# A change to a kernel

A Trainium2 kernel in Tile. Each change is traced through the code before it is run; then its result is given, and at the end why.

## The inputs

From the reference program:

~~~python
D_MODEL = 1024
BATCH = 1
SEQ = 256
DEPTH = 2
GRID_W = 64
CTX_LEN = 256
N_MIXERS = 3
N_POOL_LAYERS = len(range(0, DEPTH, N_MIXERS))
N_DIFF_LAYERS = len(range(1, DEPTH, N_MIXERS))
N_NAT_LAYERS = len(range(2, DEPTH, N_MIXERS))
D_FF = ((8 * D_MODEL // 3 + 255) // 256) * 256
N_MOD = 9
POOL_WINDOWS = (2, 4, 8, 16)
POOL_GROUPS = len(POOL_WINDOWS)
POOL_GW = D_MODEL // POOL_GROUPS
DIFF_HEADS = 8
DIFF_HD = D_MODEL // DIFF_HEADS // 2
NAT_HEADS = 16
NAT_HD = D_MODEL // NAT_HEADS
NAT_WIN_ROWS = 8
NAT_WIN_COLS = 16
ROPE_THETA = 10000.0
Q_BLOCK = 128
NORM_EPS = 1e-6
HEAD_DIM = 64
N_A_LAYERS = DEPTH // 2
N_B_LAYERS = DEPTH - N_A_LAYERS
MEM_LEN = 256
MEM_HEADS = 4
MEM_W = MEM_HEADS * HEAD_DIM
RWKV_HEADS = (D_MODEL - MEM_W) // HEAD_DIM
RWKV_W = RWKV_HEADS * HEAD_DIM
DECAY_LORA = 64
AAA_LORA = 64
GATE_LORA = 128
RWKV_SHIFT_W = 3 * RWKV_W + DECAY_LORA + AAA_LORA + GATE_LORA
A_IN_W = RWKV_SHIFT_W + MEM_W
DIL_GROUP_HEADS = 4
BLOCK = 128
def setup_inputs(seed=0):
    out = dict(first_inputs(seed))
    for name, value in second_inputs(seed + 1).items():
        if name != "x":
            out[name + "_2"] = value
    return out
def setup_inputs(seed=0):
    import zlib
    import numpy as np
    out = dict(_drawn_inputs(seed))
    spreads = {}
    factors = {'ffn_pre_norm_2': 4.526,
     'mix_norm_2': 3.098,
     'ffn_post_norm_2': 5.571,
     'mem_norm_2': 8.0,
     'mem_q_norm_2': 8.0,
     'mem_k_norm_2': 8.0,
     'a_w_up_2': 4.593,
     'a_a0_2': 3.288,
     'a_kk_scale_2': 51.008,
     'a_k_a_2': 5.88,
     'a_lnx_g_2': 26.386,
     'a_lnx_b_2': 53.551,
     'b_q_norm_2': 8.0,
     'kv_norm_2': 8.0,
     'kv_k_norm_2': 8.0,
     'rel_bias_2': 12.093}
    for name, (base, spread) in spreads.items():
        noise = np.random.default_rng([zlib.crc32(name.encode()), seed]).standard_normal(out[name].shape)
        drawn = base * np.exp(spread * noise) if base else spread * noise
        out[name] = __import__('jax').numpy.asarray(drawn.astype(out[name].dtype))
    for name, factor in factors.items():
        out[name] = (out[name] * factor).astype(out[name].dtype)
    return out
~~~

## The kernel

This version passes the check below. Parts that the changes do not touch are left out, as marked.

~~~python
import math
from contextlib import ExitStack
import concourse.bass as bass
import concourse.tile as tile
from concourse import mybir
from concourse._compat import with_exitstack
F32 = mybir.dt.float32
F32R = mybir.dt.float32r
I32 = mybir.dt.int32
U8 = mybir.dt.uint8
AF = mybir.ActivationFunctionType
ALU = mybir.AluOpType
AX = mybir.AxisListType
PSUM = bass.MemoryType.PSUM
DRAM = bass.MemoryType.DRAM
D = 1024
NC = 8
T = 256
FF = 2816
HALF = 11
EPS = 1e-6
LNX_EPS = 64e-5
LAM_INIT = 0.8 - 0.6 * math.exp(-0.3)
CONSTS = {1: [("perm", 128), ("cos", 256), ("sin", 256)],
          2: [("blk", 128), ("blk2", 2), ("smask", 256), ("gmask", 128), ("xmask", 128), ("eye", 64), ("hsel", 128)]}
NCONST = {i: sum(w for _, w in c) for i, c in CONSTS.items()}
MAGIC = 0x5F3759DF
# ... lines 28 to 34 stand in the diff
        self.drp = self.pool("drp", 1, space=DRAM)
        self.rawp, self.whp, self.wlp = self.pool("rawp", 2), self.pool("whp", 3), self.pool("wlp", 3)
        nc = self.nc
        self.ones = self.cst.tile([128, 128], F32, name="ones")
        nc.vector.memset(self.ones, 1.0)
        self.magic = self.cst.tile([128, 1], I32, name="magic")
# ... lines 41 to 57 stand in the diff
        o = 0
        for n, w in CONSTS[i]:
            setattr(self, n, t[:, o:o + w])
            o += w
        if i == 2:
            self.levels = self.page(U8, name="levels", n=12 * 128, role="lv")
            for j in range(3):
                p = self.page(name="lvf", role="x")
                self.nc.sync.dma_start(out=p, in_=self.a["levels"][:, j * 512:j * 512 + 512])
                self.nc.scalar.copy(out=self.levels[:, j * 512:j * 512 + 512], in_=p)
    def load_first(self):
# ... lines 69 to 71 left out
        self.ident = self.cst.tile([128, 128], F32, name="ident")
        nc.sync.dma_start(out=self.ident, in_=self.a["ident"])
    def page(self, dt=F32, name="pg", n=512, role=None):
        role = role or ("g" if n > 272 else "hp")
        return self.pages[role].tile([128, n], dt, tag=role, name=name)
    def bank(self, name, role="s", n=512):
        pool, tag = self.banks[role]
        return pool.tile([128, n], F32, tag=tag, name=name)
    def mm(self, name):
        return self.bank(name, "m")
    def ms(self, name):
        return self.bank(name, "s")
    def sm(self, shape, name="sm", tag=None):
        return self.smp.tile(shape, F32, tag=tag or name, name=name)
    def wblk(self, src, n):
        nc = self.nc
        raw = self.rawp.tile([128, 2048], F32, tag="raw", name="raw")
        nc.sync.dma_start(out=raw[:, :n], in_=src)
        hi = self.whp.tile([128, 2048], F32R, tag="hi", name="whi")
        lo = self.wlp.tile([128, 2048], F32R, tag="lo", name="wlo")
        h = n // 2
        for s in (slice(0, h), slice(h, n)):
            nc.scalar.copy(out=hi[:, s], in_=raw[:, s])
            nc.vector.tensor_sub(lo[:, s], raw[:, s], hi[:, s].bitcast(F32))
        return hi, lo
    def mac3(self, out, wh, wl, xh, xl, start, stop):
        mmul = self.nc.tensor.matmul
        mmul(out, lhsT=wh, rhs=xh, start=start, stop=False)
        mmul(out, lhsT=wh, rhs=xl, start=False, stop=False)
        mmul(out, lhsT=wl, rhs=xh, start=False, stop=stop)
    def split(self, hi, lo, x):
        self.nc.scalar.copy(out=hi, in_=x)
        self.nc.vector.tensor_sub(lo, x, hi.bitcast(F32))
# ... lines 105 to 107 left out
    def rsqrt(self, out, v, n, tag="rs"):
        nc = self.nc
        y = self.sm([128, n], tag + "_y")
        u = self.sm([128, n], tag + "_u")
        vi, yi = v.bitcast(I32), y.bitcast(I32)
        nc.vector.tensor_scalar(out=yi, in0=vi, scalar1=1, scalar2=None, op0=ALU.logical_shift_right)
        nc.vector.tensor_sub(yi, self.magic.to_broadcast([128, n]), yi)
        for i in range(3):
# ... lines 116 to 118 left out
            nc.vector.scalar_tensor_tensor(out=o, in0=u, scalar=1.5, in1=y, op0=ALU.add, op1=ALU.mult)
    def stats(self, x, bc=True):
        nc = self.nc
        acc = self.page(name="acc", n=256, role="st")
        for k in range(NC):
            if k == 0:
                nc.scalar.square(out=acc, in_=x[k])
            else:
                q = self.page(name="sq", n=256, role="st")
                nc.scalar.square(out=q, in_=x[k])
                nc.vector.tensor_add(acc, acc, q)
        ps = self.ms("ssp")
        for t in range(2):
            nc.tensor.matmul(ps[:, t:t + 1], lhsT=acc[:, t * 128:(t + 1) * 128], rhs=self.ones[:, 0:1], start=True, stop=True)
        v = self.sm([128, 2], "st_v")
        nc.vector.tensor_scalar(out=v, in0=ps[:, 0:2], scalar1=1.0 / D, scalar2=EPS, op0=ALU.mult, op1=ALU.add)
        r = self.sm([128, 2], "st_r")
        self.rsqrt(r, v, 2)
        if not bc:
            return r, None
        dg = self.page(name="dg", n=256, role="st")
        for t in range(2):
            nc.vector.tensor_scalar(out=dg[:, t * 128:(t + 1) * 128], in0=self.ident, scalar1=r[:, t:t + 1], scalar2=None, op0=ALU.mult)
        pb = self.ms("rbp")
        nc.tensor.matmul(pb[:, 0:T], lhsT=self.ones, rhs=dg, start=True, stop=True)
        rb = self.page(name="rb", n=256, role="st")
        nc.scalar.copy(out=rb, in_=pb[:, 0:T])
        return r, rb
# ... lines 147 to 159 left out
        for g, ps in ((0, pg), (1, pu)):
# ... lines 161 to 166 left out
        nc.scalar.copy(out=gh[:, sl], in_=sg[:, :n])
        nc.vector.tensor_sub(gl[:, sl], sg[:, :n], gh[:, sl].bitcast(F32))
    def ffn_first(self, s, x, w_in, w_out, gm, streams, post, lead=2, tail=2, fill=(), early=0):
# ... lines 170 to 172 left out
        parts = [slice(c, c + T) for c in streams]
# ... lines 174 to 221 left out
    def ada_setup(self):
# ... lines 223 to 225 left out
        self.sc = self.cst.tile([128, NC, 32], F32, name="sc")
# ... lines 227 to 229 left out
    def ada_steps(self, l, r, pools=()):
# ... lines 231 to 233 left out
        def step(k):
# ... lines 235 to 240 left out
                nc.tensor.matmul(box["ps"][32 * j:32 * j + 32, :], lhsT=self.sc[:, k, :], rhs=raw[:, j * 512:(j + 1) * 512],
                                 start=k == 0, stop=k == NC - 1, tile_position=(0, 32 * j))
            if k == NC - 1:
# ... lines 244 to 246 left out
                pt = self.ms("adt")
# ... lines 248 to 255 left out
    def vec(self, name, i=0, n=1):
        o = VEC[name] + i
        return self.vecs[:, o:o + n]
# ... lines 259 to 296 left out
    def diff_attention(self, s, xh, xl, norm1, wqkv, wo, gate):
# ... lines 298 to 300 left out
        dl = self.vec("diff_lam", 0, 4)
# ... lines 302 to 312 left out
        def rope(out, ps):
            x = self.page(name="rx", n=256, role="qt")
            nc.scalar.copy(out=x, in_=ps)
            pr = self.mm("prot")
# ... lines 317 to 321 left out
        def fm(ps, w, e, sl):
            for k in range(NC):
                c = slice(k * 256 + e * 128, k * 256 + e * 128 + 128)
                self.mac3(ps, w[0][:, c], w[1][:, c], xh[k][:, sl], xl[k][:, sl], k == 0, k == NC - 1)
# ... lines 326 to 331 left out
        for b in range(4):
            q, kt, v = {}, {}, {}
            wk = self.wblk(wqkv[4 + b], 2048)
            wq = self.wblk(wqkv[b], 2048)
# ... lines 336 to 361 left out
            po = self.bank("po", "a")
            l = self.sm([128, 4, 2], "al")
            for e in range(2):
                for t in range(2):
                    n = e * 2 + t
                    mx = self.sm([128, 2], "amx")
                    ex = []
                    for j in range(2):
                        ps = self.bank("psc", "a")
                        pr = slice(64 * j, 64 * j + 64)
# ... lines 372 to 382 left out
                    pt = self.bank("pat", "a")
# ... lines 384 to 390 left out
            ss = self.sm([128, 4], "ass")
# ... lines 392 to 405 left out
            pt = self.bank("pot", "a")
# ... lines 407 to 420 left out
    def first_block(self, s, loads):
# ... lines 422 to 427 left out
        st = {}
# ... lines 429 to 443 left out
        def parts():
            return [self.page(F32R, "xh", role="x") for _ in range(NC)], [self.page(F32R, "xl", role="x") for _ in range(NC)]
        def post(i):
            st[i] = self.stats([t[i] for t in s])
        for l in range(2):
# ... lines 449 to 469 left out
            else:
                x = parts()
                norm = mod_norm(1, 1, 3, x, "A11")
                norm(0)
                self.stage("att", dict(a=4), oh=8, pr=8, at=6, qt=8, hp=5)
# ... lines 475 to 477 left out
                x = parts()
                self.ffn_first(s, (mod_norm(1, 2, 6, x, "A12"), *x), w_in(1, 1), w_out(1, 1), (1, 8), (0,), post)
        for k in range(NC):
            nc.vector.scalar_tensor_tensor(out=s[k][0], in0=s[k][0], scalar=self.vec("final_g", k), in1=st[0][1], op0=ALU.mult, op1=ALU.mult)
    def gained(self, s, gain):
        out = []
        for k in range(NC):
            p = self.page(F32R, "xg", role="x")
            self.scaled_split(p[:, 0:T], p[:, T:2 * T], s[k], gain(k))
            out.append((p[:, 0:T], p[:, T:2 * T]))
        return out
    def fm(self, ps, w, e, x, n=NC, wc=256):
        for k in range(n):
            c = slice(k * wc + e * 128, k * wc + e * 128 + 128)
            self.mac3(ps, w[0][:, c], w[1][:, c], *x[k], k == 0, k == n - 1)
    def tm(self, ps, w, t, x):
        for k in range(NC):
            c = slice(k * 256, k * 256 + 256)
            xt = [q[:, t * 128:t * 128 + 128] for q in x[k]]
            self.mac3(ps, *xt, w[0][:, c], w[1][:, c], k == 0, k == NC - 1)
    def ffn_second(self, s, gain, w_in, w_out, before=None):
        nc = self.nc
        x = self.gained(s, gain)
        rb = self.stats(s)[1]
        g = []
        for j in range(2 * HALF):
            w = self.wblk(w_in[j], 2048)
            pg, pu = self.mm("pg_"), self.bank("pu_", "f")
            self.fm(pg[:, :T], w, 0, x)
            self.fm(pu[:, :T], w, 1, x)
# ... lines 508 to 513 left out
            g.append((p[:, 0:T], p[:, T:2 * T]))
            self.split(*g[j], m)
        for d in range(NC):
            ps = self.mm("py")
            for half in range(2):
                w = self.wblk(w_out[half * NC + d], HALF * 128)
                for k in range(HALF):
                    c = slice(k * 128, k * 128 + 128)
                    self.mac3(ps[:, :T], w[0][:, c], w[1][:, c], *g[half * HALF + k], half == 0 and k == 0, half == 1 and k == HALF - 1)
            nc.vector.scalar_tensor_tensor(out=s[d], in0=ps[:, :T], scalar=0.5, in1=s[d], op0=ALU.mult, op1=ALU.add)
    def head_kv(self, x, r, w, nb, role):
        nc = self.nc
        ks, vs = [], []
        for b in range(2 * nb):
            wb = self.wblk(w[b], 2048)
            ps = self.mm("pkv")
# ... lines 530 to 534 left out
            if b >= nb:
                vs.append(o)
                continue
            sq = self.page(name="kvs")
            nc.scalar.square(out=sq, in_=o)
            ss = self.sm([128, 8], "kss")
            nc.vector.reduce_sum(ss, sq.rearrange("p (h d) -> p h d", d=64), axis=AX.X)
            nc.vector.tensor_scalar(out=ss, in0=ss, scalar1=1.0 / 64, scalar2=EPS, op0=ALU.mult, op1=ALU.add)
            self.rsqrt(ss, ss, 8, "rh")
            nc.vector.tensor_tensor(out=o.rearrange("p (h d) -> p h d", d=64), in0=o.rearrange("p (h d) -> p h d", d=64),
                                    in1=ss.rearrange("p (h o) -> p h o", o=1).to_broadcast([128, 8, 64]), op=ALU.mult)
            pt = self.ms("pkt")
            for e in range(2):
                for t in range(2):
                    nc.tensor.transpose(pt[:, e * T + t * 128:e * T + t * 128 + 128], o[:, t * T + e * 128:t * T + e * 128 + 128], self.ident)
            kt = self.page(name="kvt", role=role)
# ... lines 551 to 561 stand in the diff
        return q
    def query_scale(self, ss, r, n, name):
        nc = self.nc
        v = self.sm([128, 2, n], name + "v")
        f = v.rearrange("p t n -> p (t n)")
        if r is None:
            nc.vector.tensor_scalar(out=v, in0=ss, scalar1=1.0 / 64, scalar2=EPS, op0=ALU.mult, op1=ALU.add)
            self.rsqrt(f, f, 2 * n, name)
            nc.vector.tensor_scalar(out=f, in0=f, scalar1=0.125, scalar2=None, op0=ALU.mult)
            return v
        rr = self.sm([128, 2], "qrr")
        nc.vector.tensor_tensor(out=rr, in0=r, in1=r, op=ALU.mult)
        for t in range(2):
            nc.vector.tensor_scalar(out=v[:, t, :], in0=ss[:, t, :], scalar1=rr[:, t:t + 1], scalar2=1.0 / 64, op0=ALU.mult, op1=ALU.mult)
        nc.vector.tensor_scalar(out=v, in0=v, scalar1=EPS, scalar2=None, op0=ALU.add)
        self.rsqrt(f, f, 2 * n, name)
        for t in range(2):
            nc.vector.tensor_scalar(out=v[:, t, :], in0=v[:, t, :], scalar1=r[:, t:t + 1], scalar2=0.125, op0=ALU.mult, op1=ALU.mult)
        return v
    def attend_out(self, po, l, out, role):
        nc = self.nc
        rl = self.sm([128, 8], "rl")
        nc.vector.reciprocal(rl, l)
        o = self.page(name="ao", role=role)
        nc.vector.tensor_tensor(out=o.rearrange("p (h d) -> p h d", d=64), in0=po.rearrange("p (h d) -> p h d", d=64),
                                in1=rl.rearrange("p (h o) -> p h o", o=1).to_broadcast([128, 8, 64]), op=ALU.mult)
        pt = self.ms("aot")
        for e in range(2):
            for t in range(2):
                nc.tensor.transpose(pt[:, e * T + t * 128:e * T + t * 128 + 128], o[:, t * T + e * 128:t * T + e * 128 + 128], self.ident)
        for e in range(2):
            self.split(*out[e], pt[:, e * T:e * T + T])
    def mem_attention(self, q, sc, kv, out, role, bank):
        nc = self.nc
        kt, v = kv[0][0], kv[1][0]
        po = self.ms("mpo")
        l = self.sm([128, 8], "ml")
        for h in range(4):
            pr = slice(64 * (h % 2), 64 * (h % 2) + 64)
            ps = self.bank("mps", bank)
            for t in range(2):
                nc.tensor.matmul(ps[:, t * T:t * T + T], lhsT=q[h // 2][pr, t * 128:t * 128 + 128], rhs=kt[pr, (h // 2) * T:(h // 2) * T + T], start=True, stop=True)
            mx = self.sm([128, 2], "mmx")
            nc.vector.reduce_max(mx, ps.rearrange("p (t k) -> p t k", t=2), axis=AX.X)
            nc.vector.scalar_tensor_tensor(out=mx, in0=mx, scalar=-1.0, in1=sc[:, :, h], op0=ALU.mult, op1=ALU.mult)
            ex = self.page(name="mex", role=role)
            for t in range(2):
                nc.scalar.activation(out=ex[:, t * T:t * T + T], in_=ps[:, t * T:t * T + T], func=AF.Exp, bias=mx[:, t:t + 1], scale=sc[:, t, h:h + 1], accum_out=l[:, t * 4 + h:t * 4 + h + 1])
            pt = self.bank("mpt", bank)
            for m in range(2):
                for t in range(2):
                    nc.tensor.transpose(pt[:, m * T + t * 128:m * T + t * 128 + 128], ex[:, t * T + m * 128:t * T + m * 128 + 128], self.ident)
            et = self.page(name="met", role=role)
            nc.scalar.copy(out=et, in_=pt)
            for t in range(2):
                o = po[:, (t * 4 + h) * 64:(t * 4 + h) * 64 + 64]
                for m in range(2):
                    nc.tensor.matmul(o, lhsT=et[:, m * T + t * 128:m * T + t * 128 + 128], rhs=v[:, m * T + h * 64:m * T + h * 64 + 64], start=m == 0, stop=m == 1)
        self.attend_out(po, l, out, role)
    def project_out(self, s, w, y, n):
        nc = self.nc
        for b in range(4):
            wb = self.wblk(w[b], n * 256)
            for e in range(2):
                ps = self.mm("pwo")
                self.fm(ps[:, :T], wb, e, y, n)
                d = 2 * b + e
                nc.vector.tensor_tensor(out=s[d], in0=ps[:, :T], in1=s[d], op=ALU.add)
    def rwkv_mix(self, s, kv):
        nc, a = self.nc, self.a
        def parts(n):
            p = [self.page(F32R, "ym", role="x") for _ in range(n)]
            return [(t[:, 0:T], t[:, T:2 * T]) for t in p]
        rb = self.stats(s)[1]
        x = []
        for k in range(NC):
            h = self.page(name="h", n=256)
            nc.vector.scalar_tensor_tensor(out=h, in0=s[k], scalar=self.vec("mix_norm", k), in1=rb, op0=ALU.mult, op1=ALU.mult)
            p = self.page(F32R, "xg", role="x")
            x.append((p[:, 0:T], p[:, T:2 * T]))
            self.split(*x[k], h)
        lora = [self.page(name="lora", role="lora") for _ in range(3)]
# ... lines 644 to 694 left out
        wq = self.wblk(w_in[10], 2048)
        ssq = self.ms("ssq")
        sq3 = ssq[:, 0:8].rearrange("p (t n) -> p t n", t=2)
        gain = self.query_gain("mem_q_norm", "mem_k_norm", 0)
        qz = [self.query(project(20 + e, wq)[:, :T], gain, sq3, e, "pj") for e in range(2)]
        sc = self.query_scale(sq3, None, 4, "mq")
        ym = parts(2)
# ... lines 702 to 706 left out
    def rwkv_pair(self, c, k0, r0, v0, wa, gl, wa0, up, bd, ar, y):
        nc = self.nc
        mm = nc.tensor.matmul
# ... lines 710 to 712 left out
        tmp = lambda name, n=256, role="tm": self.page(name=name, n=n, role=role)
        hp = lambda name, role: v4(tmp(name, 256, role))
        wide = lambda name, role: v4(tmp(name, 512, role))
        bc = lambda m, w=64: m.rearrange("p (o i) -> p o i", o=1).to_broadcast([128, 4, w])
# ... lines 717 to 723 left out
        sq = tmp("ksq")
        nc.scalar.square(out=sq, in_=kk)
        ks = self.ms("ssk")
# ... lines 727 to 731 left out
        pt = self.ms("rnt")
# ... lines 733 to 735 left out
        nc.scalar.copy(out=rt[0:2, :], in_=pt[0:2, 0:T])
# ... lines 737 to 742 left out
        cs, aa = sg[:, 0:T], sg[:, T:2 * T]
# ... lines 744 to 779 left out
        X, TQ, QT = wide("X", "xq"), wide("TQ", "tq"), wide("QT", "xq")
        tt(out=X, in0=v4(px), in1=bc(self.xmask, 128), op=ALU.mult)
        nc.scalar.copy(out=TQ, in_=bc(self.ident, 128))
        nc.scalar.copy(out=QT, in_=bc(self.ident, 128))
# ... lines 784 to 788 left out
        n1, bt, m2, n2, kt, vt = (hp(n, "sc") for n in ("n1", "bt", "m2", "n2", "kt", "vt"))
        tt(out=q4(n1), in0=rb, in1=g4(1), op=ALU.mult)
        nc.scalar.copy(out=q4(bt), in_=tb)
# ... lines 792 to 794 left out
        nc.scalar.copy(out=q4(kt), in_=tk)
# ... lines 796 to 799 left out
        nc.scalar.copy(out=vt, in_=v4(pv[:, 0:T]))
# ... lines 801 to 806 left out
        for lv in range(1, 6):
# ... lines 808 to 823 left out
        pw, py = self.bank("pw", "cw"), self.bank("py", "cy")
        W, U, Y, S = (lambda n, p=p, o=o: p[:, o + n * 64:o + n * 64 + 64] for p in (pw, py) for o in (0, T))
        TT = lambda h, n: TQ[h, n, h]
        yt, ysum = hp("yt", "yt"), self.sm([128, 4], "ysu")
        sm = lambda name, n=4: self.sm([128, n], name)
        st = None
        for n in range(4):
            for h in H:
                if st is not None:
                    mm(W(n)[h], lhsT=A(h, n), rhs=st[h], start=True, stop=False)
                mm(W(n)[h], lhsT=M2(h, n), rhs=V(h, n), start=st is None, stop=True)
            w = self.sm([128, 64], "rw")
            nc.vector.tensor_copy(w, W(n))
            for h in H:
                mm(U(n)[h], lhsT=TT(h, n), rhs=w[h], start=True, stop=True)
            u = self.sm([128, 64], "ru")
            nc.vector.tensor_copy(u, U(n))
            if n < 3:
                for h in H:
                    mm(S(n)[h], lhsT=BT(h, n), rhs=u[h], start=True, stop=False)
                    mm(S(n)[h], lhsT=KT(h, n), rhs=V(h, n), start=False, stop=True)
                ns = self.sm([128, 64], "rs")
                if st is None:
                    nc.vector.tensor_scalar(out=ns, in0=S(n), scalar1=pc[:, n:n + 1], scalar2=None, op0=ALU.mult)
                else:
                    sp = self.sm([128, 64], "rsp")
                    nc.scalar.mul(out=sp, in_=st, mul=pc[:, n:n + 1])
                    stt(out=ns, in0=S(n), scalar=pc[:, n:n + 1], in1=sp, op0=ALU.mult, op1=ALU.add)
            for h in H:
                mm(Y(n)[h], lhsT=N1(h, n), rhs=u[h], start=True, stop=False)
                if st is not None:
                    mm(Y(n)[h], lhsT=R(h, n), rhs=st[h], start=False, stop=False)
                mm(Y(n)[h], lhsT=N2(h, n), rhs=V(h, n), start=False, stop=True)
            nc.scalar.activation(out=yt[:, n], in_=Y(n), func=AF.Identity, accum_out=ysum[:, n:n + 1])
            st = ns
        mean, var = sm("ymn"), sm("yvr")
        nc.vector.tensor_scalar(out=mean, in0=ysum, scalar1=-1.0 / 64, scalar2=None, op0=ALU.mult)
        sq = hp("ysq", "yt")
        for n in range(4):
            nc.scalar.activation(out=sq[:, n], in_=yt[:, n], func=AF.Square, bias=mean[:, n:n + 1], accum_out=var[:, n:n + 1])
        nc.vector.tensor_scalar(out=var, in0=var, scalar1=1.0 / 64, scalar2=LNX_EPS, op0=ALU.mult, op1=ALU.add)
        self.rsqrt(var, var, 4, "rv")
        for n in range(4):
            nc.vector.tensor_scalar(out=yt[:, n], in0=yt[:, n], scalar1=mean[:, n:n + 1], scalar2=var[:, n:n + 1], op0=ALU.add, op1=ALU.mult)
        pf = self.bank("pyf", "cy")
        for n in range(4):
            for h in H:
                mm(pf[h, n * 64:n * 64 + 64], lhsT=yt[h, n, :], rhs=self.ident[h, h], start=True, stop=True)
        mm(pf[:, T:2 * T], lhsT=up(6 + c), rhs=gl, start=True, stop=True)
        o = self.page(name="yo", n=256, role="y")
        nc.scalar.activation(out=o, in_=pf[:, 0:T], func=AF.Identity, scale=self.vec("a_lnx_g", c), bias=self.vec("a_lnx_b", c))
        tt(out=o, in0=o, in1=bv, op=ALU.add)
        tt(out=o, in0=o, in1=pf[:, T:2 * T], op=ALU.mult)
        y[c] = o
    def memory_kv(self, l):
        nc = self.nc
        ms = [self.page(name="mem") for _ in range(4)]
        for i in range(4):
            nc.sync.dma_start(out=ms[i], in_=self.a["mem"][:, 2 * i:2 * i + 2, :])
        mk = [ms[k // 2][:, (k % 2) * T:(k % 2) * T + T] for k in range(NC)]
        x = self.gained(mk, lambda k: self.vec("mem_norm", l * 8 + k))
        r, _ = self.stats(mk, bc=False)
        return self.head_kv(x, r, self.a["mem_w_kv"][l], 1, "mkv")
    def query_gain(self, q, k, l):
        g = self.sm([128, 1], "qg")
        self.nc.vector.tensor_tensor(out=g, in0=self.vec(q, l), in1=self.vec(k, l), op=ALU.mult)
        return g
    def shared_kv(self, s):
        x = self.gained(s, lambda k: self.vec("kv_norm", k))
        r, _ = self.stats(s, bc=False)
        return self.head_kv(x, r, self.a["kv_w"], 3, "dkv")
    def bias_setup(self):
# ... lines 896 to 898 left out
        rel = self.sm([32, 12], "rel")
        ok = self.page(name="okm", n=384)
        ng = self.page(name="ngm", n=384)
        nc.sync.dma_start(out=oh[0:32, :], in_=a["onehot"])
        nc.sync.dma_start(out=rel, in_=a["rel_bias"])
        nc.sync.dma_start(out=ok[0:12, 0:L], in_=a["okm"])
        nc.sync.dma_start(out=ng[0:12, 0:L], in_=a["ngm"])
        ps = self.ms("pbias")
        nc.tensor.matmul(ps[0:12, 0:384], lhsT=rel, rhs=oh[0:32, 0:384], start=True, stop=True)
        nc.vector.tensor_tensor(out=ok[0:12, 0:L], in0=ps[0:12, 0:L], in1=ok[0:12, 0:L], op=ALU.mult)
# ... lines 909 to 969 stand in the diff
            p = [self.page(F32R, "ym", role=role) for _ in range(n)]
            return [(t[:, 0:T], t[:, T:2 * T]) for t in p]
# ... lines 972 to 978 stand in the diff
        pre(0)
# ... lines 980 to 999 stand in the diff
    NV += _w
@with_exitstack
def model_kernel(ctx, tc, a, out):
    nc = tc.nc
    with tc.manual_schedule(engines={mybir.EngineType.SP}):
        c = Core(ctx, tc, a)
# ... lines 1006 to 1012 stand in the diff
        s = [t[0] for t in s]
        c.second_block(s)
        for k in range(NC):
            nc.sync.dma_start(out=out[:, k, :], in_=s[k])
        c.close()
def _layout(i):
    import numpy as np
    def cols(v):
        return np.ascontiguousarray(v.reshape(-1, 128).T)
    def blocks(w, n=256):
        k, m = w.shape
        return np.ascontiguousarray(w.reshape(k // 128, 128, m // n, n).transpose(2, 1, 0, 3).reshape(m // n, 128, -1))
    def pairs(w):
        return np.ascontiguousarray(w.reshape(8, 128, 2, 22, 128).transpose(3, 1, 0, 2, 4).reshape(22, 128, 2048))
    def halves(w):
        return np.ascontiguousarray(w.reshape(2, 11, 128, 8, 128).transpose(0, 3, 2, 1, 4).reshape(16, 128, 1408))
    def fmaj(x):
        return np.ascontiguousarray(x.reshape(256, 8, 128).transpose(2, 1, 0))
    i = {k: np.asarray(v) for k, v in i.items()}
    z64 = np.zeros((64, 4), np.float32)
    dup = lambda v: np.ascontiguousarray(np.concatenate([v, v], axis=-1).reshape(-1, 128).T)
    v = {"diff_lam": np.concatenate([i["diff_lam"][0].T, z64])}
    for n in ("norm_g", "ada_b", "pool_scale", "final_g", "diff_subln_g"):
        v[n] = cols(i[n])
    for n in ("ffn_pre_norm", "mix_norm", "ffn_post_norm", "mem_norm", "kv_norm", "a_shift_mu", "a_w0", "a_a0",
# ... lines 1038 to 1041 left out
    o = {"vecs": np.ascontiguousarray(np.concatenate([v[n] for n, _ in VECS], axis=1))}
    o["x"], o["ctx"], o["mem"] = fmaj(i["x"]), fmaj(i["ctx"]), fmaj(i["mem_2"])
    o["cc"] = np.ascontiguousarray(np.stack([i["c"].reshape(8, 128), i["c_ctx"].reshape(8, 128)], axis=2).transpose(1, 0, 2))
    o["ada_w"] = np.ascontiguousarray(i["ada_w"])
    o["ffn_w_in"] = np.stack([pairs(w) for w in i["ffn_w_in"].reshape(4, 1024, 5632)])
    o["ffn_w_out"] = np.stack([halves(w) for w in i["ffn_w_out"].reshape(4, 2816, 1024)])
    for n in ("pre", "post"):
        o[n + "_w_in"] = np.stack([pairs(w) for w in i[f"ffn_{n}_w_in_2"]])
        o[n + "_w_out"] = np.stack([halves(w) for w in i[f"ffn_{n}_w_out_2"]])
    o["pool_w"] = np.ascontiguousarray(i["pool_w"][0].reshape(4, 2, 128, 256).transpose(2, 0, 1, 3).reshape(128, 2048))
# ... lines 1052 to 1058 stand in the diff
def _constants():
    import numpy as np
    f = np.float32
    o = {}
    c = {}
    o["ident"] = np.eye(128, dtype=f)
    p = np.arange(128)
    c["blk"] = (p[:, None] // 64 == p[None] // 64).astype(f)
    c["blk2"] = (p[:, None] // 64 == np.arange(2)[None]).astype(f)
# ... lines 1068 to 1080 left out
    c["smask"] = np.repeat((t % 64 != 0).astype(f)[None], 128, axis=0)
    s, u = np.arange(64)[:, None], np.arange(64)[None]
    two = lambda m: np.concatenate([m, m]).astype(f)
    c["gmask"] = np.concatenate([two(s < u), two(s <= u)], axis=1)
# ... lines 1085 to 1087 left out
    o["levels"] = np.ascontiguousarray(np.concatenate([m.T for m in low] + low, axis=1).astype(f))
# ... lines 1089 to 1092 left out
    for k, names in CONSTS.items():
        o[f"consts{k}"] = np.ascontiguousarray(np.concatenate([c[n] for n, _ in names], axis=1))
    bands = []
    for w in (2, 4, 8, 16):
        lo, hi = np.clip(t - w // 2, 0, 255), np.clip(t - w // 2 + w - 1, 0, 255)
        m = np.where((t[:, None] >= lo) & (t[:, None] <= hi), f(1) / (hi - lo + 1).astype(f), f(0)) - np.eye(256, dtype=f)
        bands.append(m.reshape(2, 128, 256).transpose(1, 0, 2).reshape(128, 512))
    o["band"] = np.ascontiguousarray(np.concatenate(bands, axis=1).astype(f))
# ... lines 1101 to 1105 left out
    ok = np.stack([(dist >= 0) & (dist % n == 0) & (dist // n <= 128) for n in (1, 4, 16) for _ in range(4)])
# ... lines 1107 to 1109 left out
def kernel(**inputs):
# ... lines 1111 to 1121 left out
    return _np.ascontiguousarray(got.transpose(2, 1, 0).reshape(1, T, D))
~~~

## The check

Each version is built for the chip and then run in the instruction-level simulator with its race detector on. The run must end, and the outputs must be finite and agree with the reference within bounds. A version can fail by a data race, a semaphore race, a deadlock, NaN or inf, wrong values, a read of memory that it has not written, or a refusal by the build. The simulator fills memory that was never written with NaN and refuses most reads of bytes that still belong to an earlier tile. Tile gives a tile its slot at its first write; tiles of one tag take their slots in the order in which the code first writes them, while other ready work may be reordered; a deadlock over slots is found when the kernel is built. The race detector takes semaphore waits and drains, with what follows from them, as order. Queue order serves between TensorE's matmuls and transposes, except in the row-tile case below; on another engine it does not order a compute instruction's write after an earlier compute instruction's read, whatever the distance. It also counts as data races, when nothing orders them, two engines on one PSUM bank and 32-partition quadrant, reads included; two matmuls from different row tiles of one tiling mode into one bank and quadrant; and two Pool instructions in which different Q7 cores both read or both write the same 16 partitions, the cores being counted from each operand's start partition. A wait on an engine's compute instruction covers its earlier compute instructions. Most reads of SBUF or PSUM bytes last written under another tensor's name are refused, padding included.

## Change 1, to the kernel above

~~~diff
--- before.py
+++ after.py
@@ -28,7 +28,7 @@
 class Core:
     def __init__(self, ctx, tc, a):
         self.tc, self.nc, self.a = tc, tc.nc, a
-        self.ctx, self.scopes, self.pages, self.banks = ctx, [None, None], {}, {}
+        self.ctx, self.scopes, self.pages, self.banks = ctx, [None] * 3, {}, {}
         self.cst = self.pool("cst", 1)
         self.res = self.pool("res", 1)
         self.smp = self.pool("smp", 2)
@@ -41,17 +41,18 @@
         nc.vector.memset(self.magic, MAGIC)
     def pool(self, name, bufs, ctx=None, **k):
         return (ctx or self.ctx).enter_context(self.tc.tile_pool(name=name, bufs=bufs, **k))
-    def stage(self, name, banks, base=False, **bufs):
-        for n in (1, 0) if base else (1,):
+    def stage(self, name, banks, level=2, **bufs):
+        for n in range(2, level - 1, -1):
             if self.scopes[n] is not None:
                 self.scopes[n].close()
                 self.scopes[n] = None
-        sc = self.scopes[0 if base else 1] = ExitStack()
+        sc = self.scopes[level] = ExitStack()
         self.pages.update({r: self.pool(r + name, b, sc) for r, b in bufs.items()})
         self.banks.update({r: (self.pool("m" + r + name, b, sc, space=PSUM), r) for r, b in banks.items()})
     def close(self):
-        for n in (1, 0):
-            self.scopes[n].close()
+        for n in range(2, -1, -1):
+            if self.scopes[n] is not None:
+                self.scopes[n].close()
     def load_consts(self, i):
         t = self.page(name="consts", n=NCONST[i], role="cs")
         self.nc.sync.dma_start(out=t, in_=self.a[f"consts{i}"])
@@ -551,11 +552,11 @@
             nc.scalar.copy(out=kt, in_=pt)
             ks.append(kt)
         return ks, vs
-    def query(self, ps, gain, ss, i, role):
+    def query(self, ps, gain, ss, i, role, tmp=None):
         nc = self.nc
         q = self.page(name="qz", n=256, role=role)
         nc.scalar.mul(out=q, in_=ps, mul=gain)
-        sq = self.page(name="qs", n=256)
+        sq = self.page(name="qs", n=256, role=tmp)
         nc.scalar.square(out=sq, in_=ps)
         for t in range(2):
             nc.tensor.matmul(ss[:, t, 2 * i:2 * i + 2], lhsT=sq[:, t * 128:t * 128 + 128], rhs=self.blk2, start=True, stop=True)
@@ -909,61 +910,124 @@
         nc.vector.tensor_tensor(out=ok[0:12, 0:L], in0=ok[0:12, 0:L], in1=ng[0:12, 0:L], op=ALU.add)
         self.skew = self.drp.tile([12, 128, L], F32, name="skew")
         nc.sync.dma_start(out=self.skew, in_=ok[0:12, 0:L].rearrange("p (o l) -> p o l", o=1).to_broadcast([12, 128, L]))
-    def dil_mix(self, s, kv, mkv, y):
+    def bias_pages(self):
+        flat = self.skew.rearrange("h c l -> (h c l)")
+        bt = [self.page(name="bt", n=768, role="bt") for _ in range(4)]
+        for h in range(12):
+            o = h * 128 * 383 + 127
+            src = flat[o:o + 128 * 382].rearrange("(p c) -> p c", c=382)[:, 0:T]
+            self.nc.sync.dma_start(out=bt[h % 4][:, h // 4 * T:h // 4 * T + T], in_=src)
+        return bt
+    def dil_mix(self, s, kv, mkv, bt, x, r):
         nc, a = self.nc, self.a
-        x = self.gained(s, lambda k: self.vec("mix_norm", 8 + k))
-        r, _ = self.stats(s, bc=False)
-        ssq = self.ms("ssd")
-        s3 = ssq[:, 0:32].rearrange("p (t n) -> p t n", t=2)
         gd = self.query_gain("b_q_norm", "kv_k_norm", 0)
         gm = self.query_gain("mem_q_norm", "mem_k_norm", 1)
-        q = []
-        for b in range(4):
-            w = self.wblk(a["b_w_q"][b], 2048)
-            for e in range(2):
+        q, sc = {}, {}
+        def queries(chunks, gain):
+            n = len(chunks)
+            v = self.sm([128, 2, 2 * n], f"dqv{chunks[0]}")
+            for i, c in enumerate(chunks):
+                b, e = divmod(QORDER.index(c), 2)
+                if e == 0:
+                    wq[0] = self.wblk(a["b_w_q"][b], 2048)
                 ps = self.mm("pbq")
-                self.fm(ps[:, :T], w, e, x)
-                q.append(self.query(ps[:, :T], gd if b < 3 else gm, s3, 2 * b + e, "q"))
-        sc = self.query_scale(s3, r, 16, "dq")
-        po = self.ms("dpo")
-        l = self.sm([128, 8], "dl")
-        flat = self.skew.rearrange("h c l -> (h c l)")
-        for hh in range(4):
-            bt = [self.page(name="bt", n=256, role="bt") for _ in range(3)]
-            for g in range(3):
-                h = 4 * g + hh
-                o = h * 128 * 383 + 127
-                src = flat[o:o + 128 * 382].rearrange("(p c) -> p c", c=382)[:, 0:256]
-                nc.sync.dma_start(out=bt[g], in_=src)
+                self.fm(ps[:, :T], wq[0], e, x)
+                ss = ps[:, T:T + 4].rearrange("p (t h) -> p t h", t=2)
+                q[c] = self.query(ps[:, :T], gain, ss, 0, "q", "qs")
+                nc.vector.tensor_copy(v[:, :, 2 * i:2 * i + 2], ss)
+            w = self.query_scale(v, r, 2 * n, f"dq{chunks[0]}")
+            for i, c in enumerate(chunks):
+                sc[c] = w[:, :, 2 * i:2 * i + 2]
+        wq = [None]
+        def out(p, po, l, y):
+            rl = self.sm([128, 4], "rl")
+            nc.vector.reciprocal(rl, l)
+            o = self.page(name="ao", n=256, role="ao")
+            nc.vector.tensor_tensor(out=o.rearrange("p (t h d) -> p h t d", h=2, d=64), in0=po[:, 0:T].rearrange("p (h t d) -> p h t d", t=2, d=64),
+                                    in1=rl.rearrange("p (h t o) -> p h t o", t=2, o=1).to_broadcast([128, 2, 2, 64]), op=ALU.mult)
+            pt = self.bank("aot", "pt", 1024)
+            for t in range(2):
+                nc.tensor.transpose(pt[:, t * 128:t * 128 + 128], o[:, t * 128:t * 128 + 128], self.ident)
+            self.split(*y, pt[:, 0:T])
+        def dilated(p, y):
+            po = self.bank("dpo", "po")
+            l = self.sm([128, 4], "dl")
             for t in range(2):
                 n = 128 * (t + 1)
-                ex = [self.page(name="dx", n=256, role="dx") for _ in range(3)]
-                mx = self.sm([128, 3], "dmx")
+                ps = self.bank("dps", "d", 1536)
                 for g in range(3):
-                    c, pr = g * 2 + hh // 2, slice(64 * (hh % 2), 64 * (hh % 2) + 64)
-                    ps = self.bank("dps", "f")
-                    nc.tensor.matmul(ps[:, 0:n], lhsT=q[c][pr, t * 128:t * 128 + 128], rhs=kv[0][g][pr, (hh // 2) * T:(hh // 2) * T + n], start=True, stop=True)
-                    h = 4 * g + hh
-                    nc.vector.scalar_tensor_tensor(out=ex[g][:, 0:n], in0=ps[:, 0:n], scalar=sc[:, t, h:h + 1], in1=bt[g][:, 256 - n:256], op0=ALU.mult, op1=ALU.add)
-                    nc.vector.reduce_max(mx[:, g:g + 1], ex[g][:, 0:n], axis=AX.X)
-                m1 = self.sm([128, 1], "dm1")
-                nc.vector.reduce_max(m1, mx, axis=AX.X)
-                nc.vector.tensor_scalar(out=m1, in0=m1, scalar1=-1.0, scalar2=None, op0=ALU.mult)
-                lg = self.sm([128, 3], "dlg")
-                for g in range(3):
-                    nc.scalar.activation(out=ex[g][:, 0:n], in_=ex[g][:, 0:n], func=AF.Exp, bias=m1, accum_out=lg[:, g:g + 1])
-                nc.vector.reduce_sum(l[:, t * 4 + hh:t * 4 + hh + 1], lg, axis=AX.X)
-                o = po[:, (t * 4 + hh) * 64:(t * 4 + hh) * 64 + 64]
-                for m in range(t + 1):
-                    pt = self.bank("dpt", "f")
+                    for i in range(2):
+                        pr = slice(64 * i, 64 * i + 64)
+                        nc.tensor.matmul(ps[:, i * 768 + g * n:i * 768 + g * n + n], lhsT=q[2 * g + p][pr, t * 128:t * 128 + 128], rhs=kv[0][g][pr, p * T:p * T + n], start=True, stop=True)
+                for i in range(2):
+                    ex = self.page(name="dx", n=1024, role="dx")
                     for g in range(3):
-                        nc.tensor.transpose(pt[:, g * 128:g * 128 + 128], ex[g][:, m * 128:m * 128 + 128], self.ident)
-                    et = self.page(name="det")
-                    nc.scalar.copy(out=et[:, 0:384], in_=pt[:, 0:384])
+                        nc.vector.scalar_tensor_tensor(out=ex[:, g * n:g * n + n], in0=ps[:, i * 768 + g * n:i * 768 + g * n + n], scalar=sc[2 * g + p][:, t, i:i + 1],
+                                                       in1=bt[2 * p + i][:, g * T + T - n:g * T + T], op0=ALU.mult, op1=ALU.add)
+                    m1 = self.sm([128, 1], "dm1")
+                    nc.vector.reduce_max(m1, ex[:, 0:3 * n], axis=AX.X)
+                    nc.vector.tensor_scalar(out=m1, in0=m1, scalar1=-1.0, scalar2=None, op0=ALU.mult)
+                    nc.scalar.activation(out=ex[:, 0:3 * n], in_=ex[:, 0:3 * n], func=AF.Exp, bias=m1, accum_out=l[:, 2 * i + t:2 * i + t + 1])
+                    pt = self.bank("dpt", "pt", 1024)
+                    for j in range(3 * (t + 1)):
+                        nc.tensor.transpose(pt[:, j * 128:j * 128 + 128], ex[:, j * 128:j * 128 + 128], self.ident)
+                    et = self.page(name="det", n=1024, role="dt")
+                    nc.scalar.copy(out=et[:, 0:3 * n], in_=pt[:, 0:3 * n])
+                    o = po[:, (2 * i + t) * 64:(2 * i + t) * 64 + 64]
                     for g in range(3):
-                        nc.tensor.matmul(o, lhsT=et[:, g * 128:g * 128 + 128], rhs=kv[1][g][:, m * T + hh * 64:m * T + hh * 64 + 64], start=m == 0 and g == 0, stop=m == t and g == 2)
-        self.attend_out(po, l, y[0:2], "g")
-        self.mem_attention(q[6:8], sc[:, :, 12:16], mkv, y[2:4], "g", "m")
+                        for m in range(t + 1):
+                            nc.tensor.matmul(o, lhsT=et[:, g * n + m * 128:g * n + m * 128 + 128], rhs=kv[1][g][:, m * T + (2 * p + i) * 64:m * T + (2 * p + i) * 64 + 64],
+                                             start=m == 0 and g == 0, stop=m == t and g == 2)
+            out(p, po, l, y)
+        def memory(p, y):
+            self.mem_pair(p, q[6 + p], sc[6 + p], mkv, ("d", 1536), ("pt", 1024), "po", ("dx", "dt"), lambda po, l: out(p, po, l, y))
+        y = [self.page(F32R, "ym", role="ym") for _ in range(4)]
+        y = [(t[:, 0:T], t[:, T:2 * T]) for t in y]
+        queries([0, 2, 4], gd)
+        dilated(0, y[0])
+        queries([1, 3, 5], gd)
+        queries([6, 7], gm)
+        dilated(1, y[1])
+        memory(0, y[2])
+        memory(1, y[3])
+        wo = [self.wblk(a["b_w_out"][i], 2048) for i in range(2)]
+        for ks in ((0, 1, 2), (3,)):
+            for d in range(NC):
+                w = wo[d // 4]
+                ps = self.mm("pwo")
+                for k in ks:
+                    c = (d // 2 % 2) * 1024 + k * 256 + (d % 2) * 128
+                    self.mac3(ps[:, :T], w[0][:, c:c + 128], w[1][:, c:c + 128], *y[k], k == ks[0], k == ks[-1])
+                nc.vector.tensor_tensor(out=s[d], in0=ps[:, :T], in1=s[d], op=ALU.add)
+    def mem_pair(self, p, q, sc, kv, d, pt, po, roles, out):
+        nc = self.nc
+        kt, v = kv[0][0], kv[1][0]
+        ps = self.bank("mps", *d)
+        po = self.bank("mpo", po)
+        l = self.sm([128, 4], "ml")
+        for t in range(2):
+            for i in range(2):
+                pr = slice(64 * i, 64 * i + 64)
+                nc.tensor.matmul(ps[:, (2 * i + t) * T:(2 * i + t) * T + T], lhsT=q[pr, t * 128:t * 128 + 128], rhs=kt[pr, p * T:p * T + T], start=True, stop=True)
+        mx = self.sm([128, 4], "mmx")
+        nc.vector.reduce_max(mx, ps[:, 0:1024].rearrange("p (n k) -> p n k", n=4), axis=AX.X)
+        m3 = mx.rearrange("p (i t) -> p i t", t=2)
+        nc.vector.scalar_tensor_tensor(out=m3, in0=m3, scalar=-1.0, in1=sc.rearrange("p t i -> p i t"), op0=ALU.mult, op1=ALU.mult)
+        ex = self.page(name="mex", n=1024, role=roles[0])
+        for n in range(4):
+            c = slice(n * T, n * T + T)
+            nc.scalar.activation(out=ex[:, c], in_=ps[:, c], func=AF.Exp, bias=mx[:, n:n + 1], scale=sc[:, n % 2, n // 2:n // 2 + 1], accum_out=l[:, n:n + 1])
+        pt = self.bank("mpt", *pt)
+        for n in range(8):
+            nc.tensor.transpose(pt[:, n * 128:n * 128 + 128], ex[:, n * 128:n * 128 + 128], self.ident)
+        et = self.page(name="met", n=1024, role=roles[1])
+        for i in range(2):
+            nc.scalar.copy(out=et[:, i * 512:i * 512 + 512], in_=pt[:, i * 512:i * 512 + 512])
+        for n in range(4):
+            for m in range(2):
+                h = 2 * p + n // 2
+                nc.tensor.matmul(po[:, n * 64:n * 64 + 64], lhsT=et[:, (2 * n + m) * 128:(2 * n + m) * 128 + 128], rhs=v[:, m * T + h * 64:m * T + h * 64 + 64], start=m == 0, stop=m == 1)
+        out(po, l)
     def second_block(self, s):
         a = self.a
         def parts(n, role):
@@ -972,7 +1036,7 @@
         g = lambda n, l: lambda k: self.vec(n, l * 8 + k)
         pre = lambda l: self.ffn_second(s, g("ffn_pre_norm", l), a["pre_w_in"][l], a["pre_w_out"][l])
         post = lambda l: self.ffn_second(s, g("ffn_post_norm", l), a["post_w_in"][l], a["post_w_out"][l])
-        self.stage("2", {}, base=True, x=8, st=5, mkv=2, cs=1, lv=1)
+        self.stage("2", {}, level=0, x=8, st=5, mkv=2, cs=1, lv=1)
         self.load_consts(2)
         self.stage("ffn3", dict(m=2, s=2, f=4), g=28, hp=6)
         mkv = self.memory_kv(0)
@@ -980,20 +1044,25 @@
         self.stage("rwkv", dict(m=1, s=1, g=1, l=2, cw=1, cy=1), hp=2, y=6, lora=3, yt=3, sg=1, pj=12, tm=10, tq=3, xq=4, z=2, sc=19, bd=1)
         y = self.rwkv_mix(s, mkv)
         self.project_out(s, a["a_w_out"], y, 8)
-        self.stage("ffn4", dict(m=2, s=2, f=4), hp=6, g=25, dkv=6, q=8, bt=4, dx=6)
+        self.stage("dil", dict(m=2), level=1, dkv=6, bt=4)
+        self.stage("ffn4", dict(s=2, f=4), hp=6, g=25)
         self.bias_setup()
+        bt = self.bias_pages()
         post(0)
         kv = self.shared_kv(s)
         mkv = self.memory_kv(1)
         pre(1)
-        y = parts(4, "g")
-        self.dil_mix(s, kv, mkv, y)
-        self.project_out(s, a["b_w_out"], y, 4)
+        x = self.gained(s, lambda k: self.vec("mix_norm", 8 + k))
+        r, _ = self.stats(s, bc=False)
+        self.stage("mix", dict(d=1, pt=1, po=1), q=8, qs=2, dx=4, dt=2, ao=2, ym=4)
+        self.dil_mix(s, kv, mkv, bt, x, r)
+        self.stage("ffn5", dict(s=2, f=4), hp=6, g=28)
         post(1)
 VECS = [("norm_g", 48), ("ada_b", 144), ("pool_scale", 8), ("final_g", 8), ("diff_subln_g", 1), ("diff_lam", 4),
         ("ffn_pre_norm", 16), ("mix_norm", 16), ("ffn_post_norm", 16), ("mem_norm", 16), ("kv_norm", 8),
         ("mem_q_norm", 2), ("mem_k_norm", 2), ("b_q_norm", 1), ("kv_k_norm", 1), ("a_shift_mu", 20),
         ("a_w0", 6), ("a_a0", 6), ("a_kk_scale", 6), ("a_k_a", 6), ("a_r_k", 6), ("a_lnx_g", 6), ("a_lnx_b", 6)]
+QORDER = (0, 2, 4, 1, 3, 5, 6, 7)
 VEC, NV = {}, 0
 for _n, _w in VECS:
     VEC[_n] = NV
@@ -1006,7 +1075,7 @@
         c.ada_setup()
         c.load_first()
         sx = c.res.tile([128, NC, T], F32, name="sx")
-        c.stage("1", dict(m=2, s=2), base=True, x=16, st=7, cs=1)
+        c.stage("1", dict(m=2, s=2), level=0, x=16, st=7, cs=1)
         sc = c.pool("sctx", 1, c.scopes[0]).tile([128, NC, T], F32, name="sc")
         s = [(sx[:, k, :], sc[:, k, :]) for k in range(NC)]
         c.first_block(s, [lambda: nc.sync.dma_start(out=sx, in_=a["x"]), lambda: nc.sync.dma_start(out=sc, in_=a["ctx"])])
@@ -1052,7 +1121,9 @@
     o["diff_w_qkv"], o["diff_w_o"] = blocks(i["diff_w_qkv"][0]), blocks(i["diff_w_o"][0])
     o["mem_w_kv"] = np.stack([blocks(w) for w in i["mem_w_kv_2"]])
     o["a_w_in"], o["a_w_out"] = blocks(i["a_w_in_2"][0]), blocks(i["a_w_out_2"][0])
-    o["b_w_q"], o["b_w_out"], o["kv_w"] = blocks(i["b_w_q_2"][0]), blocks(i["b_w_out_2"][0]), blocks(i["kv_w_2"])
+    wq = i["b_w_q_2"][0].reshape(1024, 8, 128)
+    o["b_w_q"], o["kv_w"] = blocks(np.concatenate([wq[:, c] for c in QORDER], axis=1)), blocks(i["kv_w_2"])
+    o["b_w_out"] = np.ascontiguousarray(blocks(i["b_w_out_2"][0]).reshape(2, 2, 128, 1024).transpose(0, 2, 1, 3).reshape(2, 128, 2048))
     o["lora"] = np.ascontiguousarray(np.concatenate([np.concatenate([i["a_w_up_2"][0], i["a_a_up_2"][0]]), i["a_g_up_2"][0]], axis=1))
     o["rel_bias"] = np.ascontiguousarray(i["rel_bias_2"])
     return o
~~~

### Trace

1. The hunks in order.
- `__init__`, `stage`, `close`: three scope levels instead of two; `level` replaces `base`.
- `query`: new `tmp` role for the `sq` page.
- `bias_pages`: four SBUF pages [128, 768], role "bt", loaded from DRAM `skew`.
- `dil_mix`: rewritten per head pair. PSUM roles m, d ("dps" 1536 columns, "mps" 1536), pt (1024), po (512). SBUF roles q, qs, dx, dt, ao, ym. Own output projection.
- `mem_pair`: new memory attention for one head pair.
- `second_block`: stages "dil" (level 1), "ffn4", "mix", "ffn5" (level 2).
- `QORDER`, `_layout`: permuted `b_w_q` columns, repacked `b_w_out` as [2, 128, 2048].

2. Scopes. `range(2, level - 1, -1)` closes 2 for level 2, closes 2 and 1 for level 1, and closes all three for level 0. Pools close innermost first. The "dil" stage stays open through ffn4, mix and ffn5 and holds m=2, dkv and bt. `x` lives in role "x" and the stats pages in "st", both level 0; `r` is in `smp`. With `bc=False`, `stats` uses `self.ms("ssp")` before the "mix" stage closes role s, so the bank is there when needed.

3. PSUM budget. ffn4 and ffn5: m 2 + s 2 + f 4 = 8 banks. Mix: m 2, d 1536 × 4 B = 6 KiB = 3 banks, pt 4 KiB = 2 banks, po 1 bank. Total 8, which fits exactly. Does mix call a closed role? `queries` uses `mm`, `query_scale` and `query_gain` use only `sm`, and `query` gets roles "q" and "qs". `attend_out` is no longer called here. Every role named is open.

4. SBUF per partition, stage pools only. Old ffn4: hp 6×1 + g 25×2 + dkv 6×2 + q 8 + bt 4 + dx 6 = 86 KiB. New ffn4 phase: 6 + 50 + 12 + bt 4×3 = 80 KiB. Mix: dkv and bt 24, q 8, qs 2, dx 16, dt 8, ao 2, ym 8 = 68 KiB. ffn5: 24 + 6 + 56 = 86 KiB, equal to the old ffn4. New `smp` tags ("dqv0", "dq0v" and the like) are tens of bytes each, while "dmx", "dlg" and the "dq" tags go. Padding may add a little, and the full total cannot be formed since `vecs` and others are left out.

5. Weight slots. `whp` and `wlp` have 3 slots. With QORDER, chunk 0 gives (b 0, e 0), chunk 2 (0, 1), chunk 4 (1, 0), chunk 1 (1, 1), chunk 3 (2, 0), chunk 5 (2, 1), 6 and 7 block 3. Block 1 stays live across `dilated(0)`, which takes no weight slot. `wo` holds two of three. No cycle over slots forms there.

6. `queries`. `fm` writes `ps[:, :256]`. `ss = ps[:, 256:260]` lies in the same bank. Does the `start=True` of the `blk2` matmul harm the query? The Trainium skill, "PSUM — Partial Sum Buffer", states that the first-matmul flag clears written-bits over the bank, not data, and the `fm` group has ended by then. Each `ss[:, t, 0:2]` is a single-matmul group, written before `tensor_copy(v[...], ss)` reads it. All of `v` is filled for i = 0..n−1 before `query_scale`.

7. Score matmuls in `dilated`, banks by column: bank 0 = 0–511, bank 1 = 512–1023, bank 2 = 1024–1535. The operands are `q[...][pr, ...]` and `kv[0][g][pr, ...]` with `pr = slice(64 * i, 64 * i + 64)`. So K = 64, and i = 0 uses row tile 0 while i = 1 uses row tile 64. M = 128, so each output covers all four quadrants. The output starts at `i * 768 + g * n`.
- t = 0, n = 128: i = 0 writes 0, 128, 256 (bank 0). i = 1 writes 768–895 and 896–1023 (bank 1), and 1024–1151 (bank 2). Each bank sees one row tile.
- t = 1, n = 256: i = 0 writes 0–255, 256–511 (bank 0) and 512–767 (bank 1). i = 1 writes 768–1023 (bank 1), 1024–1279 and 1280–1535 (bank 2). No output crosses a bank edge, but bank 1 receives both row tiles.

8. Is the pair in bank 1 ordered? Issue order at t = 1 is (g0,i0) bank 0, (g0,i1) bank 1, (g1,i0) bank 0, (g1,i1) bank 2, (g2,i0) bank 1, (g2,i1) bank 2. The pair is (g0,i1) from row tile 64 and (g2,i0) from row tile 0, in one tile `ps`, both 64-row mode, all quadrants shared. The columns are disjoint, so no data dependency links them. The Trainium skill, "PSUM — Partial Sum Buffer", states that different row tiles may not access one bank at the same time and that software must synchronise them. The check does not accept queue order across row tiles of one tiling mode in one bank and quadrant.
Could a wait between them give order indirectly? (g2,i0) needs `q[4]` and `kv[0][2]`. `q[4]` comes from ScalarE after an earlier `fm`, and TensorE already consumed it at t = 0. The slot wait for the t = 1 `ps` (d=1) falls before its first write, and so before both matmuls. The only lines between the two are two further matmuls. No semaphore or drain follows from (g0,i1) before (g2,i0). This is a row-tile bank conflict in `dilated(0)` at t = 1, and again in `dilated(1)`. In the old code each score matmul had its own "f" bank tile.

9. Readers of `ps`. Only VectorE reads it, through `scalar_tensor_tensor` with one PSUM input and `bt` in SBUF. TensorE against VectorE on one bank of one tile is serialised by Tile. The bias index `bt[2p+i][:, g*T + T - n ...]` matches the load `bt[h % 4]` at `h // 4 * T`. All 768 columns are written by the 12 DMAs.

10. `pt` and `po`. At t = 1 six transposes fill 0–767, and `et[:, 0:768]` copies exactly that. The groups in `po` at `(2i+t)*64` run one after another with K = 128, so no open group loses its bits. `out` reads `po[:, 0:256]` after all four. Tag "pt" has one slot; "aot" is first written after the last "dpt" copy, so it is released in time. `out` maps (h t d) to (t h d), and `l[:, 2i+t]` matches `rl` as (h t).

11. `mem_pair`. Columns `(2i+t)*256`: i = 0 fills bank 0 and i = 1 fills bank 1, so each row tile has its own bank. Scale `sc[:, n % 2, n // 2]` is [t, i], matching n = 2i + t. `et` block 2n + m holds keys m, and `v[:, m*T + h*64]` agrees. The `reduce_max` across two banks of `ps` reads written columns 0–1023.

12. Output projection. `wo[j]` holds blocks 2j and 2j+1 at offsets 0 and 1024. For d = 5: `wo[1]`, `5 // 2 % 2` = 0, so block 2, half 1, which is columns 640–767. The two passes add to `s[d]` separately and sum correctly.

13. Weighing. Space, slots, indices and values trace clean, with a small open risk on SBUF padding at build. The one fault found is step 8: two matmuls from different row tiles into bank 1 of "dps" with only queue order between them. It does not depend on the schedule, since no wait or drain orders the pair. The forecast is a data race reported in `dilated(0)` at t = 1.

Verdict before the run: it fails with a data race (chance of passing: 17 in 100).

### Result

The version failed with a data race.

~~~text
PsumBankConflict: PSUM bank conflict (core 0): PE WRITE(dps_24423) and the earlier PE WRITE(dps_24423) both use PSUM bank 3, partitions 0-31, and nothing orders them: the earlier instruction is PE instruction #15725 and engine PE is only synchronized with PE instructions through #15702. PSUM collision: two Tensor Engine matmuls from different row tiles (stationary operands at SBUF partitions 64 and 0, tiling mode 64x128) write the same PSUM bank quadrant (partitions 0-127 and 0-127) without ordering. The PE array runs different row tiles of one tiling mode concurrently; on trn2 this is NRT error 1004 (PSUM_COLLISION) at 4 or more fp32 columns per matmul and silently wrong sums at 1-2 columns.
Prior Instruction I-24425 :  PE Matmult out=[dt.float32@dps_24423_set+768:[[1536, 128], [1, 256]]] in=[dt.float32@kvt_21348_set+32768:[[512, 64], [1, 256]], dt.float32@qz_24280_set+16512:[[256, 64], [1, 128]]] start_tensor_calc=True stop_tensor_calc=True tile_size=(64, 128) tile_position=(64, 0) 
Current Instruction I-24428 :  PE Matmult out=[dt.float32@dps_24423_set+512:[[1536, 128], [1, 256]]] in=[dt.float32@kvt_21520_set:[[512, 64], [1, 256]], dt.float32@qz_24352_set+128:[[256, 64], [1, 128]]] start_tensor_calc=True stop_tensor_calc=True tile_size=(64, 128) tile_position=(0, 0) 
~~~

## Trying a fix

Step 8 found this: the earlier write at `dps` column 768 (row tile 64) and the current one at 512 (row tile 0) share the tile's second bank, PSUM bank 3. Each head needs its own `dps` tile; the single "d" slot then orders heads through VectorE's reads.

~~~diff
--- before.py
+++ after.py
@@ -955,13 +955,12 @@
             for t in range(2):
                 n = 128 * (t + 1)
-                ps = self.bank("dps", "d", 1536)
-                for g in range(3):
-                    for i in range(2):
-                        pr = slice(64 * i, 64 * i + 64)
-                        nc.tensor.matmul(ps[:, i * 768 + g * n:i * 768 + g * n + n], lhsT=q[2 * g + p][pr, t * 128:t * 128 + 128], rhs=kv[0][g][pr, p * T:p * T + n], start=True, stop=True)
                 for i in range(2):
+                    ps = self.bank("dps", "d", 1024)
+                    pr = slice(64 * i, 64 * i + 64)
+                    for g in range(3):
+                        nc.tensor.matmul(ps[:, g * n:g * n + n], lhsT=q[2 * g + p][pr, t * 128:t * 128 + 128], rhs=kv[0][g][pr, p * T:p * T + n], start=True, stop=True)
                     ex = self.page(name="dx", n=1024, role="dx")
                     for g in range(3):
-                        nc.vector.scalar_tensor_tensor(out=ex[:, g * n:g * n + n], in0=ps[:, i * 768 + g * n:i * 768 + g * n + n], scalar=sc[2 * g + p][:, t, i:i + 1],
+                        nc.vector.scalar_tensor_tensor(out=ex[:, g * n:g * n + n], in0=ps[:, g * n:g * n + n], scalar=sc[2 * g + p][:, t, i:i + 1],
                                                        in1=bt[2 * p + i][:, g * T + T - n:g * T + T], op0=ALU.mult, op1=ALU.add)
                     m1 = self.sm([128, 1], "dm1")
@@ -981,5 +980,5 @@
             out(p, po, l, y)
         def memory(p, y):
-            self.mem_pair(p, q[6 + p], sc[6 + p], mkv, ("d", 1536), ("pt", 1024), "po", ("dx", "dt"), lambda po, l: out(p, po, l, y))
+            self.mem_pair(p, q[6 + p], sc[6 + p], mkv, ("d", 1024), ("pt", 1024), "po", ("dx", "dt"), lambda po, l: out(p, po, l, y))
         y = [self.page(F32R, "ym", role="ym") for _ in range(4)]
         y = [(t[:, 0:T], t[:, T:2 * T]) for t in y]
~~~

Each `dps` tile now holds one head's row tile, and the next tile's first write waits for VectorE's reads of the last. At n = 256 the outputs end at columns 256, 512 and 768, inside their banks. The mix stage drops from 8 banks to 7, and `mem_pair` still gets its 1024 columns. Slots are taken and released in code order, so a deadlock is unlikely. A later fault that the race hid remains possible. Chance of passing: 85 in 100.

The patched version passed the check.

The pass bears the cause out. A tile for each head is one cure, not the only one: one tile would also do if no bank of it took both row tiles, as in `mem_pair`. Neither version was run on a chip. It gives up an overlap: the scores of i = 1 can no longer be written before VectorE has read those of i = 0, even where their banks differ. Head pairs and QORDER stay. One PSUM bank stays unused in "mix".

## Why change 1 failed

The rule, from the message and from the Trainium skill, "PSUM — Partial Sum Buffer": different row tiles of one tiling mode may not write one bank and quadrant at the same time, and software must order them. Before the change, each score matmul had its own `self.bank("dps", "f")` tile, so no two shared a bank unordered.

A chip can be harmed: for two such writes at the same time that skill page reports error 1004 at four or more fp32 columns, and these matmuls write 256.

The trace in hindsight. Steps 7 and 8 decided it, and they hold. The result settles step 4's open doubt on SBUF padding, which rested on left-out lines: the failing version was built and ran up to the conflict. That stop left the values untested against the reference; the patched version's pass covers them, and with them steps 9 to 12 as far as the check compares outputs. Of step 3's budget, the patched version changes d from three banks to two.

To carry over. When a change lets matmuls from different row tiles write into one PSUM tile, map each fp32 output's columns to 512-column banks and its partitions to quadrants for every loop trip. Check that no bank and quadrant receives two row tiles of one tiling mode unless a wait or a drain orders the writes.
